# A change to a kernel

A Trainium2 kernel in Tile. Each change is traced through the code before it is run; then its result is given, and at the end why.

## The inputs

From the reference program:

~~~python
D_MODEL = 1024
BATCH = 1
SEQ = 1024
DEPTH = 2
BRANCH_W = D_MODEL // 2
N_BRANCHES = 3
POOL_WINDOWS = (2, 4, 8, 16)
POOL_GROUPS = 4
POOL_GROUP_W = BRANCH_W // POOL_GROUPS
RET_HEADS = 4
RET_HEAD_DIM = BRANCH_W // RET_HEADS
RET_CHUNK = 128
ROPE_BASE = 10000.0
RWKV_HEAD_DIM = 64
RWKV_HEADS = BRANCH_W // RWKV_HEAD_DIM
RWKV_W_LORA = 64
RWKV_A_LORA = 64
RWKV_SHIFT_W = 3 * BRANCH_W + RWKV_W_LORA + RWKV_A_LORA
IN_SPLIT_SIZES = (BRANCH_W, BRANCH_W, BRANCH_W, BRANCH_W, BRANCH_W, BRANCH_W,
                  RWKV_SHIFT_W, BRANCH_W, N_BRANCHES * D_MODEL)
D_IN = sum(IN_SPLIT_SIZES)
NORM_EPS = 1e-6
RET_NORM_EPS = 1e-5
RWKV_NORM_EPS = 64e-5
kernel_name = "hybrid_pool_retention_rwkv7_gated_parallel"
_drawn_inputs = setup_inputs
def setup_inputs(seed: int = 0) -> dict:
    key = jax.random.key(seed)
    ks = jax.random.split(key, 24)
    L, D, W = DEPTH, D_MODEL, BRANCH_W
    nrm = jax.random.normal
    f32 = jnp.float32
    return {
        "x": nrm(ks[0], (BATCH, SEQ, D), f32),
        "c": nrm(ks[1], (BATCH, D), f32),
        "positions": jnp.broadcast_to(jnp.arange(SEQ, dtype=jnp.int32), (BATCH, SEQ)),
        "norm_g": 1.0 + 0.05 * nrm(ks[2], (L, D), f32),
        "w_ada": 0.5 * D ** -0.5 * nrm(ks[3], (L, D, 3 * D), f32),
        "b_ada": 0.01 * nrm(ks[4], (L, 3 * D), f32),
        "w_in": D ** -0.5 * nrm(ks[5], (L, D, D_IN), f32),
        "pool_w": POOL_GROUP_W ** -0.5 * nrm(ks[6], (L, POOL_GROUPS, POOL_GROUP_W, POOL_GROUP_W), f32),
        "pool_scale": 1.0 + 0.1 * nrm(ks[7], (L, W), f32),
        "ret_norm_g": 1.0 + 0.05 * nrm(ks[8], (L, W), f32),
        "rwkv_shift_mu": jax.random.uniform(ks[9], (L, RWKV_SHIFT_W), f32),
        "rwkv_w0": jax.random.uniform(ks[10], (L, W), f32, -6.0, 1.0),
        "rwkv_w2": 0.5 * RWKV_W_LORA ** -0.5 * nrm(ks[11], (L, RWKV_W_LORA, W), f32),
        "rwkv_a0": 0.1 * nrm(ks[12], (L, W), f32),
        "rwkv_a2": 0.5 * RWKV_A_LORA ** -0.5 * nrm(ks[13], (L, RWKV_A_LORA, W), f32),
        "rwkv_k_k": 0.85 + 0.05 * nrm(ks[14], (L, W), f32),
        "rwkv_k_a": 1.0 + 0.05 * nrm(ks[15], (L, W), f32),
        "rwkv_r_k": 0.1 * nrm(ks[16], (L, RWKV_HEADS, RWKV_HEAD_DIM), f32),
        "rwkv_ln_w": 1.0 + 0.05 * nrm(ks[17], (L, W), f32),
        "rwkv_ln_b": 0.01 * nrm(ks[18], (L, W), f32),
        "w_branch": W ** -0.5 * nrm(ks[19], (L, N_BRANCHES, W, D), f32),
        "w_out": D ** -0.5 * nrm(ks[20], (L, D, D), f32),
        "final_g": 1.0 + 0.05 * nrm(ks[21], (D,), f32),
    }
def setup_inputs(seed=0):
    import zlib
    import numpy as np
    out = dict(_drawn_inputs(seed))
    spreads = {}
    factors = {'b_ada': 4.673,
     'pool_scale': 3.8,
     'ret_norm_g': 7.291,
     'rwkv_w2': 7.6,
     'rwkv_a0': 8.0,
     'rwkv_k_k': 4.199,
     'rwkv_k_a': 4.306,
     'rwkv_ln_w': 6.786,
     'rwkv_ln_b': 46.861}
    for name, (base, spread) in spreads.items():
        noise = np.random.default_rng([zlib.crc32(name.encode()), seed]).standard_normal(out[name].shape)
        drawn = base * np.exp(spread * noise) if base else spread * noise
        out[name] = __import__('jax').numpy.asarray(drawn.astype(out[name].dtype))
    for name, factor in factors.items():
        out[name] = (out[name] * factor).astype(out[name].dtype)
    return out
~~~

## The kernel

This version passes the check below. Parts that the changes do not touch are left out, as marked.

~~~python
import math
from collections import deque
from contextlib import ExitStack
import concourse.bass as bass
import concourse.tile as tile
from concourse import mybir
from concourse._compat import with_exitstack
F32 = mybir.dt.float32
F32R = mybir.dt.float32r
I32 = mybir.dt.int32
AF = mybir.ActivationFunctionType
ALU = mybir.AluOpType
PSUM = bass.MemoryType.PSUM
DRAM = bass.MemoryType.DRAM
P = 128
D = 1024
T = 1024
L = 2
W = 512
HF = 512
# ... lines 21 to 29 left out
_n = 0
# ... lines 31 to 34 left out
):
    VEC[_k] = _n
    _n += _c
NVEC = _n
CST = {}
_n = 0
# ... lines 41 to 43 left out
):
    CST[_k] = _n
    _n += _c
NCST = _n
# ... lines 48 to 64 left out
_n = 0
SHIFT, SCALE = {}, {}
for _c, _k in ((0, 1), (1, 1), (2, 1), (3, 1), (4, 2), (6, 2)):
    _o = sum(len(a[1]) for a in ADA)
    for _i in range(_k):
        SCALE[_c + _i], SHIFT[_c + _i] = _o + _i, _o + _k + _i
    ADA.append((_c, [8 + _c + _i for _i in range(_k)] + [_c + _i for _i in range(_k)], _n))
    _n += 4 * _k
for _c in (16, 20):
    ADA.append((_c, [_c + _i for _i in range(4)], _n))
# ... lines 75 to 98 stand in the diff
    def slot(tag, n, w=HF):
        def f(s, dt=F32):
            return tp.tile([P, w], dt, tag=tag, name=nm(s), bufs=n)
        return f
    t_rk = slot("rk", 4)
    t_lt = slot("lt", 4)
# ... lines 105 to 111 left out
    def mx(s):
        t = ps_m.tile([P, HF], F32, tag="mx", name=nm(s))
        if len(mxq) == 2:
            behind[t.name] = mxq.popleft()
        mxq.append(t.name)
        return t
    two = ps_c.tile([P, 2 * HF], F32, tag="two", name="two")
    turn = [0]
    def cyt():
        turn[0] ^= 1
        return two[:, turn[0] * HF : (turn[0] + 1) * HF]
    def hb(s):
        return hp_.tile([P, HF], F32R, tag="hb", name=nm(s))
    def r8(s):
        return rp.tile([P, 2048], F32, tag="r8", name=nm(s))
    cact = cp.tile([P, 8], F32, name="cact")
    nc.sync.dma_start(out=cact, in_=cvec)
    o = CST["bone"]
    cst = cp.tile([P, o], F32, name="cst")
    bone = cp.tile([P, P], F32R, name="bone")
# ... lines 132 to 136 left out
    for l in range(L):
        v = cp.tile([P, NVEC], F32, name=f"vec{l}")
        vec.append(v)
    fixed = cp.tile([P, 4], F32, name="fixed")
# ... lines 141 to 144 left out
    xst = cp.tile([P, P], F32, name="xst")
    nc.gpsimd.memset(xst, 0.0)
    mod = [cp.tile([P, 24], F32, name=f"mod{l}") for l in range(L)]
    acoef = [cp.tile([P, 8], F32, name=f"acoef{l}") for l in range(L)]
    omu = [cp.tile([P, 13], F32, name=f"omu{l}") for l in range(L)]
    oka = [cp.tile([P, 4], F32, name=f"oka{l}") for l in range(L)]
# ... lines 151 to 169 left out
    def cond_act():
        cth = sp.tile([P, 8], F32, tag="mn", name=nm("cth"))
# ... lines 172 to 175 left out
    def ada_load(l, g, slot_, ws, n):
        for _ in range(n):
            w = slot_("wada")
            nc.sync.dma_start(out=w, in_=w_ada[l, ADA[g][2] + len(ws)])
            ws.append(w)
    def ada(l, g, slot_, gap=2200, acc_=t_lt, ws=None):
        n = len(ADA[g][1])
        W_ = n * P
        acc = acc_("ada_acc")[:, 0:W_]
        late = ws is None
        ws = [] if late else ws
        part = acc if late else mx("ada_ps")[:, 0:W_]
        for kt in range(NKT):
            i, o = divmod(kt * W_, HF)
            if late and o == 0:
# ... lines 191 to 194 left out
            else:
                nc.vector.scalar_tensor_tensor(
                    part if kt < NKT - 1 else acc, w, cact[:, kt : kt + 1], part, op0=ALU.mult, op1=ALU.add
                )
            yield gap
        if late:
            yield wait(acc)
        ps = mx("adaps")
        for m in range(n):
            mmul(ps[:, m : m + 1], acc[:, m * P : (m + 1) * P], ones)
        ada_end(l, g, ps)
        yield
    def ada_end(l, g, ps):
        c, cols, _ = ADA[g]
        n = len(cols)
        p = sum(len(a[1]) for a in ADA[:g])
# ... lines 211 to 224 left out
    def rope_tables():
        yield 15000
        MAGIC = 12582912.0
        TWO_PI = 2.0 * math.pi
        cw, left = [], TWO_PI
        for _ in range(3):
            e = 2.0 ** (math.frexp(left)[1] - 8)
            cw.append(math.floor(left / e) * e)
            left -= cw[-1]
        cw.append(left)
        PI_F = 3.1415925
# ... lines 236 to 242 stand in the diff
            n = mi("nrot")
            for big in (4096.0, 1.0):
                nc.vector.tensor_scalar(n, ang, 1.0 / (TWO_PI * big), MAGIC, op0=ALU.mult, op1=ALU.add)
                nc.vector.tensor_scalar_sub(n, n, MAGIC)
                for cc in cw:
                    nc.vector.scalar_tensor_tensor(ang, n, -cc * big, ang, op0=ALU.mult, op1=ALU.add)
                yield 6000
            m = mi("over")
            nc.vector.tensor_scalar_add(n, ang, math.pi / 2)
            nc.vector.tensor_scalar(m, n, math.pi, -TWO_PI, op0=ALU.is_gt, op1=ALU.mult)
# ... lines 253 to 262 left out
    xd = [dp.tile([8, 2, P, HF], F32, name=f"xd{l}") for l in range(1)]
    gd = dp.tile([3, 8, 2, P, HF], F32, name="gd")
    hd = [dp.tile([8, 2, P, HF], F32, name=f"hd{l}") for l in range(L)]
    od = [dp.tile([3, 4, 2, P, HF], F32, name=f"od{l}") for l in range(L)]
    names = ("st", "norm", "post", "rwkv", "mix", "ada")
    lanes = {k: deque() for k in names}
# ... lines 269 to 312 stand in the diff
                    if x.space == PSUM:
# ... lines 314 to 320 stand in the diff
    def advance(k):
        q = lanes[k]
# ... lines 323 to 333 stand in the diff
        settle()
        names = [x.tensor.name if hasattr(x, "tensor") else x.name for x in aps]
        t = max(ready.get(n, 0.0) for n in names) + spare
        if len(mxq) == 2:
            t = max(t, ready.get(mxq[0], 0.0) + 600)
# ... lines 339 to 345 stand in the diff
        return max(0.0, t - clock[0])
    def side(*gens):
        q = [[clock[0], g] for g in gens]
        while q:
            e = min(q, key=lambda e: e[0])
            if e[0] > clock[0]:
                yield e[0] - clock[0]
                continue
            settle()
            try:
                dt = next(e[1])
            except StopIteration:
                q.remove(e)
                continue
            e[0] = max(e[0], clock[0]) + (dt or 0.0)
# ... lines 361 to 369 left out
    def pump():
        for k in names:
            while lanes[k] and due[k] <= clock[0] and advance(k):
                pass
    def drain(*ks):
        while any(lanes[k] for k in ks):
            for k in ks:
                if lanes[k]:
                    clock[0] = max(clock[0], due[k])
                    advance(k)
    def finish(k, task):
        while task in lanes[k]:
            clock[0] = max(clock[0], due[k])
            advance(k)
    def add(k, task):
        if not lanes[k]:
            due[k] = clock[0]
        lanes[k].append(task)
        return task
    def mmul(out, lhsT, rhs, start=True, stop=True, timed=False, **kw):
        n = rhs.free_size()
        fast = rhs.dtype == F32R
        settle()
        await_(out, *(() if timed else (lhsT, rhs)))
        m = lhsT.free_size()
        clock[0] += (n + 32) / 2.4 if fast else 2 * max(n, 1.6 * m - 92, m - 16) * 0.875
        return nc.tensor.matmul(out, lhsT=lhsT, rhs=rhs, start=start, stop=stop, **kw)
    def trans(out, in_, timed=False):
        settle()
        await_(out, *(() if timed else (in_,)))
        clock[0] += 109.0
# ... lines 401 to 411 left out
    def plan():
        for l in range(L):
            yield from ((l, it) for it in plan_layer(l))
    def plan_layer(l):
# ... lines 416 to 418 left out
        done = 0
        while done < 4 or prog.get((l, 3), 0) < 10 or pools:
            if done < 4 and prog.get((l, done), -1) >= 0:
                done += 1
                if done < 4:
                    yield from RW(done)
                yield from RT(done - 1)
            elif pools and 4 - len(pools) <= done and len(lanes["mix"]) < 2:
                yield from pools.popleft()
            elif 24 - len(gates) < EARLY[done]:
# ... lines 429 to 432 left out
        while lanes["rwkv"] or lanes["mix"]:
# ... lines 434 to 443 left out
    assert [next(planner)[1] for _ in range(3)] == FIRST
    wready = deque()
    def wprep(big=False):
# ... lines 447 to 470 left out
        for j in range(2):
            if t is not None:
                o = j * D
                hi, lo = t[:, o : o + HF].bitcast(F32R), t[:, o + HF : o + D].bitcast(F32R)
            else:
                hi = wp.tile([P, HF], F32R, tag="wh", name=nm("wh"), bufs=3)
                lo = wp.tile([P, HF], F32R, tag="wl", name=nm("wl"), bufs=3)
# ... lines 478 to 492 left out
    def acc_ps():
        return ps_a.tile([P, HF], F32, tag="acc", name=nm("acc"))
    def split(src, hi, lo, eng=nc.gpsimd):
        nc.scalar.copy(hi, src)
        eng.tensor_tensor(lo, src, hi.bitcast(F32), op=ALU.subtract)
    def sq_acc(acc, x, first, eng=nc.vector):
# ... lines 499 to 506 left out
        nc.gpsimd.tensor_tensor(x, x, mhalf.to_broadcast([P, x.free_size()]), op=ALU.pow)
    def rstd_task(accs, res, late=True):
        n = accs[0].free_size() // P
        ps = mx("ssps")
        for i, acc in enumerate(accs):
# ... lines 512 to 530 left out
    def norm_task(l, xs, acc, res, wait, late):
# ... lines 532 to 563 left out
    def affine_hi(l, kt, x, res, eng=None):
# ... lines 565 to 567 left out
        hi, lo = hb("hhi"), hb("hlo")
# ... lines 569 to 574 left out
        eng.tensor_tensor(r[1], x, r[0].bitcast(F32), op=ALU.subtract)
    def pool_task(l, g, u, sg):
        pw = [sp.tile([P, P], F32R, tag=f"pw{j}", name=nm("pw"), bufs=1) for j in range(2)]
# ... lines 578 to 582 left out
        for h in range(2):
            ux = u[h]
            cur, step = ux, 1
            while step < w:
                nxt = t_mo("pt")
                lo = 2 * step - 1
# ... lines 589 to 617 left out
    def layer_norm(y, n, w, eps, tile_, eng=nc.vector):
# ... lines 619 to 634 left out
        eng.tensor_tensor(yc3, yc3, var.unsqueeze(2).to_broadcast([P, n, w]), op=ALU.mult)
        return yc
    def ret_task(l, hd, qT, kT, vT, sg):
# ... lines 638 to 643 left out
        for h in range(2):
# ... lines 645 to 680 left out
            yield wait(sm, vt, *(x for x in R if x is not None), spare=1500)
            ops = mx("ro")
# ... lines 683 to 705 left out
    def rwkv_task(l, hp, kT, rT, vp, lt, lw):
# ... lines 707 to 809 left out
        def scores(h):
# ... lines 811 to 818 left out
            for q in range(2):
                c0 = 8 * h + 4 * q
                gps = [mx("g"), cyt()]
                for j in range(4):
                    for hd in range(2):
                        rows = slice(64 * hd, 64 * hd + 64)
# ... lines 825 to 846 left out
        def invert():
# ... lines 848 to 855 left out
            yield wait(two)
            M3, L3 = (x.rearrange("p (t s) -> p t s", s=32) for x in (M, Lo))
            tm = t_ri("tm")[0:64, :]
            for i in range(1, 31):
                n = 31 - i
                pr = tm[:, 0 : n * i].rearrange("p (t s) -> p t s", s=i)
                nc.vector.tensor_tensor(
                    pr,
                    L3[:, i + 1 :, i : i + 1].to_broadcast([64, n, i]),
                    M3[:, i : i + 1, 0:i].to_broadcast([64, n, i]),
                    op=ALU.mult,
                )
                nc.vector.tensor_tensor(M3[:, i + 1 :, 0:i], M3[:, i + 1 :, 0:i], pr, op=ALU.add)
# ... lines 869 to 873 left out
            start[0] = at(MT)
        def states():
            for q in range(4):
                yield wait(G, Z)
                ps = mx("av")
# ... lines 879 to 890 left out
        whole[1] = at(G)
        yield until(start[0] + 400)
        left = []
        for q in range(2):
            ps = mx("m1")
# ... lines 896 to 899 left out
            left.append(max(whole[1], at(MT)) + 300)
# ... lines 901 to 903 left out
        for q in range(2):
            yield max(until(left[q]), 1500.0)
            ps = mx("m2")
# ... lines 907 to 915 left out
        SS = [sp.tile([P, P], F32, tag="S", name=nm("S"), bufs=2) for _ in range(2)]
# ... lines 917 to 919 left out
        yout = []
        for c in range(16):
# ... lines 922 to 924 left out
                y = t_ri("y")
            S, Sn = SS[par], SS[1 - par]
            pcc = pc[:, c : c + 1]
            SP = sp.tile([P, P], F32, tag="SP", name=nm("SP"), bufs=1)
            nc.scalar.activation(SP, S, AF.Copy, scale=pcc)
# ... lines 930 to 943 stand in the diff
            for hd in range(2):
                cols = slice(64 * hd, 64 * hd + 64)
                u0 = (16 * hd + c) * P
                mmul(ch[0:65, cols], Gf[:, u0 + 64 : u0 + 129], xst[:, cols])
            nc.vector.tensor_copy(Z[0:64, c, :], ch[0:64, 0:P])
            yield wait(Z)
            mmul(ch[:, P : 2 * P], BKt[:, c, :], Z[:, c, :])
            for hd in range(2):
                rw = slice(64 * hd, 64 * hd + 64)
                nc.vector.scalar_tensor_tensor(
                    Sn[rw, rw], ch[rw, P + 64 * hd : P + 64 * hd + 64], pc[rw, c : c + 1], SP[rw, rw],
# ... lines 955 to 967 left out
            yout.append(nc.scalar.copy(y[64 * par : 64 * par + 64, o : o + P], cy[0:64, 0:P]).ins)
            yield wait(Sn)
            if c % 8 == 7:
                h = c // 8
                yn = layer_norm(y, 8, 64, RWKV_EPS, t_ri, nc.gpsimd)
                posts[l, hp, h] = add("post", rwkv_post(l, hp, h, yn, bvs[h]))
    def rwkv_post(l, hp, h, yn, bv):
        yield 6500
        yield wait(yn, spare=3000)
        ps = mx("yt")
# ... lines 978 to 983 left out
    def shift_evac(l, mui, ps, h, am_prev, dst):
# ... lines 985 to 987 left out
        if h == 0:
            nc.gpsimd.memset(dst[:, 0:1], 0.0)
            carry = sp.tile([P, 1], F32, tag="carry", name=nm("carry"), bufs=6)
# ... lines 991 to 999 left out
    def rotary(ps, h, dst):
        for i in (h, 2):
            if rope[i] is None:
# ... lines 1003 to 1005 left out
        lo, hi = ps[0:64, :], ps[64:128, :]
        t = mo("rot")
        nc.vector.tensor_tensor(dst, ps, rope[h], op=ALU.mult)
        nc.vector.scalar_tensor_tensor(t[0:64, :], hi, -1.0, sin, op0=ALU.mult, op1=ALU.mult)
        nc.vector.tensor_tensor(t[64:128, :], lo, sin, op=ALU.mult)
# ... lines 1011 to 1017 left out
    def lora_load(l):
        raw = wp.tile([P, W], F32, tag="wr", name=nm("lraw"), bufs=3)
        nc.sync.dma_start(out=raw, in_=lora_w[l])
        lw = [cp.tile([P, W], F32R, tag=f"lw{j}", name=nm("lw")) for j in range(2)]
        split(raw, *lw, nc.vector)
        return lw
    def silu2(s, ps):
# ... lines 1025 to 1030 stand in the diff
            d = mo("lt")
            ams["lora"] = shift_evac(l, 12, ps, h, ams.get("lora"), d)
            nc.scalar.activation(d[0:64, :], d[0:64, :], AF.Tanh)
            r = [t_lt("lt", F32R) for _ in range(2)]
            st.setdefault("lt", [None, None])[h] = r
            split(d, *r, nc.vector)
        elif kind in ("k", "r", "v"):
            i = item[1]
            mui = {"k": 0, "r": 4, "v": 8}[kind] + i
            if kind == "v":
                d = t_vp("vp")
            else:
                d = t_rk(kind)
            st.setdefault(item, [None, None])[h] = d
            ams[item] = shift_evac(l, mui, ps, h, ams.get(item), d)
            if kind == "v" and h == 1:
                st[("task", i)] = rwkv_task(l, i, st[("k", i)], st[("r", i)], st[("v", i)], st["lt"], lw)
                add("rwkv", st[("task", i)])
        elif kind == "wg":
            i = item[1]
            o = st.pop(("o", i, h))
# ... lines 1052 to 1055 left out
        elif kind == "gate":
# ... lines 1057 to 1059 left out
            store(gd[item[1], item[2], h], s)
        elif kind == "pu":
            u = t_mi("pu")
            pv = st.setdefault(item, [None, None])
# ... lines 1064 to 1069 left out
        elif kind in ("pg", "rg"):
            s = mi("silu")
            silu2(s, ps)
            st.setdefault(item, [None, None])[h] = s
            if h == 1:
                i = item[1]
                if kind == "pg":
                    add("mix", pool_task(l, i, st[("pu", i)], st[item]))
                else:
                    add("mix", ret_task(l, i, st[("rq", i)], st[("rk", i)], st[("rv", i)], st[item]))
        elif kind in ("rq", "rk"):
            d = mi(kind)
            st.setdefault(item, [None, None])[h] = d
            rotary(ps, h, d)
        elif kind == "rv":
            d = mi("rv")
            st.setdefault(item, [None, None])[h] = d
# ... lines 1087 to 1100 left out
    def xdma(h, *kts):
        for kt in kts:
            xt = (mi if h == 0 else t_ri if kt < 7 else t_rk)("x")
            nc.sync.dma_start(out=xt, in_=xT[kt, h])
            xin[h].append(xt)
# ... lines 1106 to 1115 left out
    def sums(h):
        ssp[h] = mx("ssps")
# ... lines 1118 to 1141 left out
    def affine(h, kt):
        x = xin[h][kt]
        b, a = mod[0][:, SHIFT[kt] : SHIFT[kt] + 1], acoef[0][:, kt : kt + 1]
        hi, lo = hb("hhi"), hb("hlo")
        nc.scalar.activation(hi, x, AF.Identity, bias=b, scale=a)
        nc.scalar.activation(x, x, AF.Identity, bias=b, scale=a)
        h_cur[h].append((hi, lo))
    def low(eng, h, kt):
        hi, lo = h_cur[h][kt]
        eng.tensor_tensor(lo, xin[h][kt], hi.bitcast(F32), op=ALU.subtract)
# ... lines 1152 to 1158 left out
    def wsp(j, *tiles):
        for i in tiles:
            o = j * D
            hi, lo = wbig[i][:, o : o + HF].bitcast(F32R), wbig[i][:, o + HF : o + D].bitcast(F32R)
# ... lines 1163 to 1174 left out
    with tc.manual_schedule(engines={ET.PE, ET.DVE, ET.Activation, ET.Pool}):
# ... lines 1176 to 1180 left out
        def both(kt, eng=None):
# ... lines 1182 to 1198 left out
        for g, n in ((2, 4), (3, 2)):
            for _ in range(n):
                w = wp.tile([P, HF], F32, tag=("wh", "wl")[_ % 2], name=nm("wada"), bufs=3)
# ... lines 1202 to 1210 left out
        normed(0, 2, 3, eng=G_)
# ... lines 1212 to 1215 left out
        normed(0, 4, eng=G_)
# ... lines 1217 to 1237 left out
        acc6[1] = [ps_c.tile([P, HF], F32, tag="ch", name=nm("acc")), cyt(), cyt()]
# ... lines 1239 to 1241 left out
        normed(0, 5, 6, eng=G_)
# ... lines 1243 to 1251 left out
        normed(0, 7, eng=G_)
# ... lines 1253 to 1262 left out
        normed(1, 4, eng=G_)
# ... lines 1264 to 1269 left out
        normed(1, 5, eng=G_)
# ... lines 1271 to 1274 left out
        normed(1, 6, 7, eng=V)
# ... lines 1276 to 1278 left out
        mms(1, 5, 2)
        both(6, V)
        both(7, V)
        wprep(True)
        wprep()
        mms(0, 6)
# ... lines 1285 to 1291 stand in the diff
    for i in range(3):
        evac(FIRST[i], acc6[0][i], 0)
    for i in range(3):
        evac(FIRST[i], acc6[1][i], 1)
    wprep()
    setup_rest()
    add("mix", rope_tables())
    late_ada = [(0, g) for g in (6, 7)] + [(1, g) for g in range(8)]
    for l in range(L):
# ... lines 1301 to 1314 left out
        if l:
            first = [wready.popleft() for _ in range(3)]
            assert [it for it, _ in first] == FIRST
            for h in range(2):
                finish("norm", ntask[h])
                for it, ws in first:
                    if h == 1 and it == first[0][0]:
                        wprep()
                    evac(it, in_tile(ws, h), h)
        while wready[0][0] != ("merge",):
            it, ws = wready.popleft()
            if ws is None:
                clock[0] = max(clock[0], min((due[k] for k in names if lanes[k]), default=0.0))
                pump()
                wprep()
                continue
            wprep()
            for h, ps in enumerate(in_tile2(ws)):
                evac(it, ps, h)
        wready.popleft()
        while wready[0][0][0] != "forms" and (lanes["rwkv"] or lanes["mix"]):
            it, ws = wready.popleft()
            if ws is None:
                clock[0] = max(clock[0], min(due[k] for k in names if lanes[k]))
                pump()
                wprep()
                continue
            wprep()
            for h, ps in enumerate(in_tile2(ws)):
                evac(it, ps, h)
        assert not lanes["rwkv"] and not lanes["mix"]
        gate_ada = []
        add("ada", iter([30000]))
        while late_ada:
            task = add("ada", ada(*late_ada.pop(0), t_lt))
            if len(gate_ada) < 2:
                gate_ada.append(task)
        TT = [[] for _ in range(4)]
        raws = []
        def load_h(kt, tile_):
            for k, h in ((kt, 0), (kt, 1), (kt + 4, 0), (kt + 4, 1)):
                x = (next(tile_) if kt == 2 else tile_)("traw")
                nc.sync.dma_start(out=x, in_=hd[l][k, h])
                raws.append(x)
        def form(f, room):
            sub = lambda o, x, y: nc.vector.tensor_tensor(o, x, y, op=ALU.subtract)
            for kt in range(4):
# ... lines 1362 to 1364 left out
                elif f == 1:
                    sub(b12, b22, b12)
                    sub(b22, b22, b11)
                elif f == 3:
                    sub(b21, b21, b22)
                x = (b11, b22, b12, b21)[f]
                hi, lo = room(kt)
                split(x, hi, lo, nc.vector if kt % 2 else nc.gpsimd)
                TT[f].append((hi, lo))
# ... lines 1374 to 1401 left out
        drain("post")
# ... lines 1403 to 1410 left out
        def wsplit(x):
            hi = wp.tile([P, HF], F32R, tag="wh", name=nm("wh"), bufs=3)
            lo = wp.tile([P, HF], F32R, tag="wl", name=nm("wl"), bufs=3)
# ... lines 1414 to 1460 left out
        def load_o(n, h):
# ... lines 1462 to 1464 left out
            for kt in range(4):
                o = mo("ol")
                nc.sync.dma_start(out=o, in_=od[l][n, kt, h])
                hi, lo = (x.bitcast(F32R) for x in at_[2 * kt : 2 * kt + 2])
# ... lines 1469 to 1537 left out
        while wready[0][0][0] != "out":
# ... lines 1539 to 1541 left out
            if it[0] == "wg":
                for h, ps in enumerate(in_tile2(ws)):
                    evac(it, ps, h)
            elif it[0] == "gate":
# ... lines 1546 to 1549 left out
            else:
                n, d0 = it[1], it[2]
                assert brs.popleft() == (n, d0)
                if (n, d0) == (1, 4):
                    next_o(2, 0)
                for d, h in [(d, h) for h in range(2) for d in (d0, d0 + 1)]:
# ... lines 1556 to 1562 left out
                    s = gates.pop((n, d, h))
# ... lines 1564 to 1568 left out
                    gs_free.append(gs_used.pop((n, d, h)))
                    merged[d][h] = m
                    if n == 2:
                        unsplit.append((d, h))
                    while unsplit and gleft[l] == 0:
                        d_, h_ = unsplit.popleft()
                        a, b = hb("mhi"), hb("mlo")
                        split(merged[d_][h_], a, b, nc.vector)
                        merged[d_][h_] = (a, b)
        if l:
            drain("ada")
        for task in gate_ada:
            finish("ada", task)
# ... lines 1582 to 1587 left out
        for part, (h, sl) in enumerate(parts):
            if sl.start == 0:
                xs = [None] * 8
                acc = t_rk("ssum")
            for i, d in enumerate(out_order(l, part)):
                it, ws = wready.popleft()
                assert it == ("out", d, part)
                last = (i, h) == (7, 1)
                while last and len(wready) < 3 and l + 1 < L:
                    wprep(big=True)
                if not last:
                    wprep()
                    if kept(l) and part:
                        while len(wready) < 2 and wready[-1][0][:2] != ("out", 7):
# ... lines 1602 to 1608 left out
                ps = acc_ps()[:, 0 : xr.free_size()]
# ... lines 1610 to 1617 left out
                if d == 7:
                    sq = mo("sq")[:, sl]
                    nc.vector.tensor_tensor(sq, xr, xr, op=ALU.mult)
                    if l + 1 == L:
                        warm = sp.tile([P, 4], F32, tag="rn", name=nm("warm"))[:, 0:1]
                        nc.scalar.activation(warm, acc[:, 0:1], AF.Sqrt)
                else:
                    sq_acc(acc[:, sl], xr, i == 0)
                if l + 1 == L:
                    nc.scalar.activation(xr, xr, AF.Copy, scale=vv(0, "final_g", d))
            if l + 1 < L:
                drain("ada")
                ntask[h] = add("norm", norm_task(l + 1, xs, [acc, sq], h_next[h], 2500 + 2500 * h, h))
            else:
# ... lines 1632 to 1637 stand in the diff
    arr = {}
    x = f("x").reshape(T, D)
    arr["xT"] = np.ascontiguousarray(x.T.reshape(8, P, 2, HF).transpose(0, 2, 1, 3))
    arr["cvec"] = np.ascontiguousarray(f("c").reshape(8, P).T)
    arr["pos"] = f("positions").reshape(1, T)
    col = lambda a, n: a.reshape(L, n, P).transpose(0, 2, 1)
# ... lines 1644 to 1652 left out
    arr["vecs"] = np.ascontiguousarray(np.concatenate([col(a, n) for a, n in parts], axis=2))
    c = np.zeros((P, NCST), np.float32)
    def put(k, a):
        c[:, CST[k] : CST[k] + a.shape[1]] = a
    p = np.arange(P)
    put("ident", np.eye(P, dtype=np.float32))
# ... lines 1659 to 1675 left out
    for _, cols, _ in ADA:
        n = len(cols)
        a = wa[..., cols, :].reshape(L, 2 * n, 4 // n, P, n * P)
        ws.append(a.transpose(0, 1, 3, 2, 4).reshape(L, 2 * n, P, HF))
# ... lines 1680 to 1688 left out
    for it in ITEMS:
        kind = it[0]
        if kind == "lora":
            a = tile8(np.concatenate([w_in[:, :, rw + 512 : rw + 576], w_in[:, :, rw + 1600 : rw + 1664]], axis=2))
        elif kind == "gate":
            o = gate0 + it[1] * D + it[2] * P
            a = tile8(w_in[:, :, o : o + P])
        elif kind == "br":
            o = it[2] * P
            a = w_br[:, it[1], :, o : o + 2 * P].reshape(L, 4, P, 2, P).transpose(0, 2, 3, 1, 4).reshape(L, P, D)
        elif kind == "out":
            a = tile8(w_out[:, :, it[1] * P : (it[1] + 1) * P])
        else:
            o = base[kind] + it[1] * P
            a = tile8(w_in[:, :, o : o + P])
        ws.append(a)
# ... lines 1705 to 1709 left out
_INS = ["xT", "cvec", "pos", "vecs", "consts", "w_ada", "w_all", "pool_w", "lora_w"]
def kernel(**inputs):
# ... lines 1712 to 1716 left out
    args = [
        nc.dram_tensor(f"in_{k}", arrays[k].shape, mybir.dt.from_np(arrays[k].dtype), kind="ExternalInput").ap()
        for k in _INS
    ]
    o = nc.dram_tensor("out_t", (8, 2, P, HF), F32, kind="ExternalOutput").ap()
    with tile.TileContext(nc) as tc:
        trunk_kernel(tc, *args, o)
# ... lines 1724 to 1726 left out
~~~

## The check

Each version is built for the chip and then run in the instruction-level simulator with its race detector on. The run must end, and the outputs must be finite and agree with the reference within bounds. A version can fail by a data race, a semaphore race, a deadlock, NaN or inf, wrong values, a read of memory that it has not written, or a refusal by the build. The simulator fills memory that was never written with NaN and refuses most reads of bytes that still belong to an earlier tile. Tile gives a tile its slot at its first write; tiles of one tag take their slots in the order in which the code first writes them, while other ready work may be reordered; a deadlock over slots is found when the kernel is built. The race detector takes semaphore waits and drains, with what follows from them, as order. Queue order serves between TensorE's matmuls and transposes, except in the row-tile case below; on another engine it does not order a compute instruction's write after an earlier compute instruction's read, whatever the distance. It also counts as data races, when nothing orders them, two engines on one PSUM bank and 32-partition quadrant, reads included; two matmuls from different row tiles of one tiling mode into one bank and quadrant; and two Pool instructions in which different Q7 cores both read or both write the same 16 partitions, the cores being counted from each operand's start partition. A wait on an engine's compute instruction covers its earlier compute instructions. Most reads of SBUF or PSUM bytes last written under another tensor's name are refused, padding included.

## Change 1, to the kernel above

~~~diff
--- before.py
+++ after.py
@@ -75,24 +75,321 @@
     _n += 8
 FIRST = [("lora",), ("k", 0), ("r", 0)]
 EARLY = (4, 6, 8, 10, 12)
+ORDER = ("PE", "DVE", "ACT", "POOL", "SP")
+NEXT = {"PE": 54, "DVE": 34, "ACT": 34, "POOL": 78, "SP": 60}
+BIAS = {"rwkv": -3000, "evac": -500, "post": -200, "ada": 1500}
+class Op:
+    __slots__ = (
+        "eng", "fn", "args", "kw", "outs", "ins_", "lane", "key", "n", "late", "allocs", "after", "free",
+        "left", "users", "ready", "start", "end", "occ", "dur", "inst", "no_dep", "own_dep", "idx",
+    )
+    @property
+    def ins(self):
+        return self
+class Proxy:
+    def __init__(self, log, eng, real):
+        self._log, self._eng, self._real = log, eng, real
+    def __getattr__(self, name):
+        real = getattr(self._real, name)
+        def f(*a, **k):
+            return self._log.call(self._eng, name, real, a, k)
+        return f
+class PoolProxy:
+    def __init__(self, log, pool, bufs, n=""):
+        self._log, self._pool, self._bufs, self._n = log, pool, bufs, n
+    def tile(self, shape, dt, tag=None, name=None, bufs=None):
+        t = self._pool.tile(shape, dt, **{k: v for k, v in (("tag", tag), ("name", name), ("bufs", bufs)) if v})
+        if tag is not None:
+            self._log.tag[t.tensor.name] = (self._n + tag, bufs or self._bufs)
+        return t
+def pieces(x):
+    ap = [tuple(d) for d in x.ap]
+    off = x.offset
+    if x.space == DRAM:
+        return (0, 1), [(off, off + sum((n - 1) * abs(s) for s, n in ap) + 1)]
+    (ps, pn), dims = ap[0], ap[1:]
+    row, col = divmod(off, ps) if ps else (x.start_partition, off)
+    dims = sorted((d for d in dims if d[0] and d[1] > 1), reverse=True)
+    width = 1
+    while dims and dims[-1][0] <= width:
+        s, n = dims.pop()
+        width += (n - 1) * s
+    at = [col]
+    for s, n in dims:
+        if len(at) * n > 64:
+            width += (n - 1) * s
+            continue
+        at = [a + i * s for a in at for i in range(n)]
+    if x.space == PSUM:
+        lo, hi = min(at) // HF, (max(at) + width - 1) // HF
+        return (0, P), [(lo * HF, (hi + 1) * HF)]
+    return (row, row + pn), sorted((a, a + width) for a in at)
+def meet(a, b):
+    if a[0][1] <= b[0][0] or b[0][1] <= a[0][0]:
+        return False
+    i = j = 0
+    x, y = a[1], b[1]
+    while i < len(x) and j < len(y):
+        if x[i][1] <= y[j][0]:
+            i += 1
+        elif y[j][1] <= x[i][0]:
+            j += 1
+        else:
+            return True
+    return False
+def covers(a, b):
+    return (
+        len(a[1]) == 1 and a[0][0] <= b[0][0] and b[0][1] <= a[0][1]
+        and a[1][0][0] <= b[1][0][0] and b[1][-1][1] <= a[1][0][1]
+    )
+class Log:
+    def __init__(self, nc, tc):
+        self.nc, self.tc = nc, tc
+        self.on = False
+        self.ops = []
+        self.tag = {}
+        self.acc = {}
+        self.lane = ""
+        self.vector = Proxy(self, "DVE", nc.vector)
+        self.scalar = Proxy(self, "ACT", nc.scalar)
+        self.gpsimd = Proxy(self, "POOL", nc.gpsimd)
+        self.tensor = Proxy(self, "PE", nc.tensor)
+        self.sync = Proxy(self, "SP", nc.sync)
+    def call(self, eng, name, real, a, k):
+        is_ap = lambda x: hasattr(x, "tensor") and hasattr(x, "ap")
+        aps = [x for x in a if is_ap(x)] + [v for q, v in k.items() if q != "out" and is_ap(v)]
+        if "out" in k:
+            outs, ins = [k["out"]], aps
+        else:
+            outs, ins = aps[:1], aps[1:]
+        o = Op()
+        o.eng, o.fn, o.args, o.kw, o.outs, o.ins_ = eng, real, a, k, outs, ins
+        o.lane, o.n, o.late, o.inst = self.lane, name, not self.on, None
+        o.no_dep = o.own_dep = None
+        o.after, o.free, o.allocs = {}, [], []
+        o.idx = len(self.ops)
+        reads = ins + (outs if name == "matmul" and k.get("start") is False else [])
+        for x, w in [(x, False) for x in reads] + [(x, True) for x in outs]:
+            if x.space == DRAM and x.tensor.name.startswith(("in_", "out_t")):
+                continue
+            r = pieces(x)
+            old = self.acc.setdefault(x.tensor.name, [])
+            keep = []
+            for p, pw, pr in old:
+                if (w or pw) and p is not o and meet(r, pr):
+                    o.after[p] = max(o.after.get(p, 0), 1)
+                    if w and covers(r, pr):
+                        continue
+                keep.append((p, pw, pr))
+            keep.append((o, w, r))
+            self.acc[x.tensor.name] = keep
+        self.ops.append(o)
+        if not self.on:
+            o.inst = real(*a, **k)
+        return o
+    def times(self, o):
+        out = o.outs[0]
+        n = max(x.free_size() for x in o.outs + o.ins_)
+        if o.eng == "PE":
+            m = o.args[1].free_size() if o.n == "transpose" else o.kw["lhsT"].free_size()
+            n = out.free_size()
+            rows = (o.args[1] if o.n == "transpose" else o.kw["lhsT"]).partition_size()
+            if o.n != "transpose" and o.kw["rhs"].dtype == F32R:
+                occ = 227 * n / 512 if n >= 256 else 120
+            else:
+                occ = max(n * 0.846, m * 0.8) + 3
+            if rows == 64 and out.partition_size() == P:
+                occ /= 2
+            return occ, occ + 190
+        if o.eng == "SP":
+            return 340, 2200
+        if o.eng == "ACT":
+            d = 215 + 0.75 * n + 45 * (len(o.ins_) - 1)
+            return d - 95, d
+        if o.eng == "POOL":
+            if o.n == "memset":
+                return 60 + n, 100 + n
+            if n <= 16:
+                d = (1650 if n > 4 else 1010) if len(o.ins_) > 1 else 190
+            else:
+                d = 190 + 2.15 * n
+            return d - 45, d
+        if o.n == "reciprocal":
+            d = 240 + 5.86 * n
+            return d - 80, d
+        if o.n == "transpose":
+            return 1960, 2030
+        if o.n == "tensor_tensor_scan":
+            return 185, 265
+        wide = [x for x in o.ins_ if x.free_size() == n]
+        d = 155 + 1.05 * n + 45 * (len(o.ins_) - len(wide))
+        if len(wide) < 2 and all(x.space != PSUM for x in o.ins_ + o.outs):
+            d = 170 + 0.62 * n
+        return d - 84, d
+    def plan(self):
+        ops = self.ops
+        todo = [o for o in ops if not o.late]
+        last = {}
+        slots, queue = {}, {}
+        seen = {}
+        for o in ops:
+            for x in o.ins_ + o.outs:
+                t = x.tensor.name
+                if t in self.tag:
+                    last.setdefault(t, []).append(o)
+                    if t in seen:
+                        if seen[t] is not o:
+                            o.after.setdefault(seen[t], 2)
+                    else:
+                        seen[t] = o
+                        tag, bufs = self.tag[t]
+                        if tag not in slots:
+                            slots[tag], queue[tag] = [0.0] * bufs, []
+                        if not o.late:
+                            o.allocs.append(t)
+                            queue[tag].append(t)
+        left = {}
+        owner = {}
+        for t, us in last.items():
+            held = us[0].late
+            us = {o for o in us if not o.late}
+            left[t] = len(us)
+            if held and us:
+                slots[self.tag[t][0]].pop()
+            for o in us:
+                owner.setdefault(o, []).append(t)
+        ends = {t: 0.0 for t in last}
+        for o in todo:
+            o.occ, o.dur = self.times(o)
+            o.key = o.idx + BIAS.get(o.lane, 0)
+            o.after = {p: v for p, v in o.after.items() if not p.late}
+            o.left = len(o.after)
+            o.users = []
+            o.ready = 0.0
+        for o in todo:
+            for p in o.after:
+                p.users.append(o)
+        cand = {e: [] for e in ORDER}
+        free = {e: 0.0 for e in ORDER}
+        parked = {}
+        dma = 0.0
+        def offer(o):
+            for t in list(o.allocs):
+                tag = self.tag[t][0]
+                q = queue[tag]
+                if tag == "mx":
+                    ok = slots[tag] and t == next(x for x in q if seen[x].lane == o.lane)
+                else:
+                    ok = len(slots[tag]) > q.index(t)
+                if not ok:
+                    parked.setdefault(tag, []).append(o)
+                    return
+                s = min(slots[tag])
+                slots[tag].remove(s)
+                q.remove(t)
+                o.allocs.remove(t)
+                o.ready = max(o.ready, s)
+                if q and parked.get(tag):
+                    again.append(tag)
+            cand[o.eng].append(o)
+        again = []
+        def retry():
+            while again:
+                tag = again.pop()
+                ps = sorted(parked.pop(tag, []), key=lambda o: o.key)
+                for o in ps:
+                    offer(o)
+        for o in todo:
+            if not o.left:
+                offer(o)
+        retry()
+        done = []
+        while len(done) < len(todo):
+            best = None
+            for e in ORDER:
+                if cand[e]:
+                    t = max(free[e], min(o.ready for o in cand[e]))
+                    if best is None or t < best[0]:
+                        best = t, e
+            assert best is not None, f"order stuck {len(done)} of {len(todo)}"
+            t, e = best
+            c = cand[e]
+            now = [o for o in c if o.ready <= t]
+            o = min(now, key=lambda o: o.key)
+            if e != "PE" and o.occ > 100:
+                soon = [h for h in c if h.lane == "rwkv" and h.key < o.key and t < h.ready < t + 0.7 * o.occ]
+                if soon:
+                    fits = [x for x in now if t + x.occ < min(h.ready for h in soon) + 100]
+                    if fits:
+                        o = min(fits, key=lambda o: o.key)
+                    else:
+                        o = min(soon, key=lambda h: h.ready)
+                        t = o.ready
+            c.remove(o)
+            o.start = t
+            free[e] = t + o.occ
+            o.end = t + o.dur
+            if e == "SP":
+                b = 4 * o.outs[0].partition_size() * o.outs[0].free_size()
+                dma = max(dma, t + 900) + b * 0.0032
+                o.end = max(t + 2050, dma + 900)
+            done.append(o)
+            for u in o.users:
+                gap = 0.0
+                if u.eng == "PE" and e == "PE":
+                    gap = o.occ - o.dur
+                elif u.eng == e != "SP":
+                    gap = 20
+                else:
+                    gap = 78 if u.eng == "POOL" else NEXT[e] if u.eng == "PE" else 36
+                if u.after[o] == 2:
+                    u.ready = max(u.ready, o.start)
+                else:
+                    u.ready = max(u.ready, o.end + gap)
+                u.left -= 1
+                if not u.left:
+                    offer(u)
+            for x in owner.get(o, ()):
+                ends[x] = max(ends[x], o.end + 60)
+                left[x] -= 1
+                if not left[x]:
+                    tag = self.tag[x][0]
+                    slots[tag].append(ends[x])
+                    again.append(tag)
+            retry()
+        return sorted(done, key=lambda o: (o.start, o.idx))
+    def emit(self):
+        for o in self.plan():
+            o.inst = o.fn(*o.args, **o.kw)
+            if o.no_dep is not None:
+                self.tc.declare_no_dep(o.inst.ins, o.no_dep.inst.ins, reason="reads the other bank of two")
+            if o.own_dep is not None:
+                self.tc.add_manual_dep(
+                    o.inst.ins,
+                    o.own_dep.inst.ins.name,
+                    mybir.DependencyInfo(mybir.DependencyClass.Sync, mybir.DependencyReason.DATA),
+                    reason="read the same bank of two",
+                )
 @with_exitstack
 def trunk_kernel(ctx, tc, xT, cvec, pos, vecs, consts, w_ada, w_all, pool_w, lora_w, out):
-    nc = tc.nc
-    cp = ctx.enter_context(tc.tile_pool(name="cp", bufs=1))
-    hp_ = ctx.enter_context(tc.tile_pool(name="hb", bufs=32))
-    wp = ctx.enter_context(tc.tile_pool(name="wp", bufs=2))
-    gp = ctx.enter_context(tc.tile_pool(name="gp", bufs=1))
-    rp = ctx.enter_context(tc.tile_pool(name="rp", bufs=4))
-    tp = ctx.enter_context(tc.tile_pool(name="tp", bufs=4))
-    sp = ctx.enter_context(tc.tile_pool(name="sp", bufs=2))
-    ps_a = ctx.enter_context(tc.tile_pool(name="psa", bufs=3, space=PSUM))
-    ps_m = ctx.enter_context(tc.tile_pool(name="psm", bufs=2, space=PSUM))
-    ps_c = ctx.enter_context(tc.tile_pool(name="psc", bufs=1, space=PSUM))
+    nc = Log(tc.nc, tc)
+    def pool(name, bufs, **kw):
+        return PoolProxy(nc, ctx.enter_context(tc.tile_pool(name=name, bufs=bufs, **kw)), bufs, "")
+    cp = pool("cp", 1)
+    hp_ = pool("hb", 32)
+    wp = pool("wp", 2)
+    gp = pool("gp", 1)
+    rp = pool("rp", 4)
+    tp = pool("tp", 4)
+    sp = pool("sp", 2)
+    ps_a = pool("psa", 3, space=PSUM)
+    ps_m = pool("psm", 2, space=PSUM)
+    ps_c = pool("psc", 1, space=PSUM)
     dp = ctx.enter_context(tc.tile_pool(name="dp", bufs=1, space=DRAM))
     uid = [0]
     def gtile(s):
         return gp.tile([P, 32 * P + 8], F32, tag="G", name=nm(s))
-    pin = tc.keep_in_program_order
+    pin = lambda o: o
     def nm(s):
         uid[0] += 1
         return f"{s}_{uid[0]}"
@@ -236,7 +533,7 @@
         for h in range(2):
             s = slice(h * HF, (h + 1) * HF)
             pi = t_mi("posi", I32)[:, 0:HF]
-            tc.keep_in_program_order(nc.sync.dma_start(out=pi, in_=pos[:, s].to_broadcast([P, HF])))
+            nc.sync.dma_start(out=pi, in_=pos[:, s].to_broadcast([P, HF]))
             ang = mi("ang")
             nc.vector.tensor_copy(ang, pi)
             nc.vector.tensor_scalar_mul(ang, ang, cs("freq"))
@@ -269,44 +566,36 @@
     due = {k: 0.0 for k in names}
     clock = [0.0]
     ET = mybir.EngineType
-    idle_at = {ET.DVE: 0.0, ET.Activation: 0.0, ET.Pool: 0.0}
+    idle_at = {"DVE": 0.0, "ACT": 0.0, "POOL": 0.0}
     ready = {}
     mxq = deque()
     behind = {}
     seen = [None]
-    def cost(i, e, ins, outs):
+    def cost(o):
+        ins, outs = o.ins_, o.outs
         n = max(x.free_size() for x in ins + outs)
-        if e == ET.Activation:
+        if o.eng == "ACT":
             return 215 + 0.75 * n + 90 * (len(ins) - 1)
-        if e == ET.Pool:
+        if o.eng == "POOL":
             return 1100 if n <= 16 and len(ins) > 1 else 260 + 2.1 * n
-        kind = type(i).__name__
-        if kind == "InstReciprocal":
+        if o.n == "reciprocal":
             return 225 + 5.86 * n
-        if "Transpose" in kind or getattr(i, "is_tensor_tensor_scan", False):
+        if o.n in ("transpose", "tensor_tensor_scan"):
             return 225 + 1.8 * n
         wide = [x for x in ins if x.free_size() == n]
         return 225 + (1.05 if len(wide) > 1 and all(x.space != PSUM for x in wide) else 0.9) * n
     def settle():
         if seen[0] is None:
             return
-        insts = nc.cur_bb.bb.instructions
-        for j in range(seen[0], len(insts)):
-            i = insts[j]
-            e = i.engine
-            if e not in idle_at and e != ET.PE and e != ET.SP:
-                continue
-            ins, outs = (
-                [b for b in (getattr(x, "bass_ap", None) for x in y) if b is not None] for y in (i.ins, i.outs)
-            )
-            if not outs:
-                continue
+        for j in range(seen[0], len(nc.ops)):
+            o = nc.ops[j]
+            e, ins, outs = o.eng, o.ins_, o.outs
             t = max([ready.get(x.tensor.name, 0.0) for x in ins] + [0.0])
             base = t if any(x.space == PSUM for x in ins) else clock[0]
-            if e == ET.PE:
+            if e == "PE":
                 t = clock[0] + 280
-            elif e != ET.SP:
-                c = cost(i, e, ins, outs)
+            elif e != "SP":
+                c = cost(o)
                 idle_at[e] = max(idle_at[e], base) + c
                 t = max(t + c, idle_at[e]) + 80
                 for x in ins:
@@ -314,7 +603,7 @@
                         ready[x.tensor.name] = max(ready.get(x.tensor.name, 0.0), t)
             for x in outs:
                 ready[x.tensor.name] = t
-        seen[0] = len(insts)
+        seen[0] = len(nc.ops)
     def await_(out, *ins):
         names = [x.tensor.name for x in ins] + [behind.pop(out.tensor.name, "")]
         clock[0] = max(clock[0], *(ready.get(n, 0.0) for n in names))
@@ -323,11 +612,13 @@
         if not q:
             return False
         settle()
+        was, nc.lane = nc.lane, k
         try:
             dt = next(q[0])
         except StopIteration:
             q.popleft()
             dt = 0.0
+        nc.lane = was
         due[k] = max(due[k], clock[0]) + (dt or 0.0)
         return True
     def wait(*aps, spare=0.0):
@@ -339,7 +630,7 @@
         return max(0.0, t - clock[0])
     def pace(limit=900.0):
         settle()
-        return max(0.0, idle_at[ET.DVE] - clock[0] - limit)
+        return max(0.0, idle_at["DVE"] - clock[0] - limit)
     def at(*aps):
         return clock[0] + wait(*aps)
     def until(t):
@@ -930,14 +1221,10 @@
             cy = cyt()
             sa = mmul(cy[:, 0:P], jt(AR, slice(0, P), c), S)
             if c:
-                tc.declare_no_dep(sa.ins, yout[-1], reason="reads the other bank of two")
+                sa.no_dep = yout[-1]
+                sa.after[yout[-1]] = 2
             if c > 1:
-                tc.add_manual_dep(
-                    sa.ins,
-                    yout[-2].name,
-                    mybir.DependencyInfo(mybir.DependencyClass.Sync, mybir.DependencyReason.DATA),
-                    reason="read the same bank of two",
-                )
+                sa.own_dep = yout[-2]
             nc.vector.tensor_tensor(xst[0:64, :], cy[64:128, 0:P], AV[:, c * P : (c + 1) * P], op=ALU.add)
             yield wait(xst)
             ch = ps_c.tile([P, HF], F32, tag="ch", name=nm("ch"))
@@ -1025,6 +1312,10 @@
         nc.scalar.activation(s, ps, AF.Tanh, scale=0.5)
         nc.vector.scalar_tensor_tensor(s, s, 1.0, ps, op0=ALU.add, op1=ALU.mult)
     def evac(item, ps, h):
+        nc.lane = "evac"
+        evac_(item, ps, h)
+        nc.lane = ""
+    def evac_(item, ps, h):
         l, st, ams, lw = L_
         kind = item[0]
         if kind == "lora":
@@ -1285,7 +1576,8 @@
         mms(0, 7)
         mms(1, 6)
         mms(1, 7)
-    seen[0] = len(nc.cur_bb.bb.instructions)
+    seen[0] = len(nc.ops)
+    nc.on = True
     add("st", store_all([(hd[0][kt, h], xin[h][kt]) for h in range(2) for kt in range(8)]))
     L_ = (0, {}, {}, [])
     L_[3].extend(lora_load(0))
@@ -1632,6 +1924,8 @@
                 add("norm", final_task(list(xs), [acc[:, sl], sq], h, sl))
         drain("norm", "st") if l + 1 == L else None
         h_cur = h_next
+    with tc.manual_schedule(engines={ET.PE, ET.DVE, ET.Activation, ET.Pool, ET.SP}):
+        nc.emit()
 def _pack(inputs):
     import numpy as np
     f = lambda k: np.ascontiguousarray(np.asarray(inputs[k]))
~~~

### Trace

1. Hunks in order.
- New classes: `Log` records each engine call, `Proxy` and `PoolProxy` wrap the engines and pools, and `pieces`, `meet` and `covers` compute overlaps. `plan` and `emit` list-schedule the recorded calls.
- Pools are wrapped with unchanged buffer counts: psa 3, psm 2, psc 1. `pin` becomes the identity.
- The `posi` DMA loses its program-order pin.
- `cost` and `settle` read `nc.ops` instead of the basic block.
- `advance` sets `nc.lane`. `pace` uses the key "DVE".
- In the chunk loop, the no-dep and manual-dep calls become fields on `sa`.
- `evac` sets a lane around `evac_`.
- `nc.on = True` follows the first manual block. At the end `nc.emit()` runs under a manual schedule that includes SP.

2. Two phases. `call` sets `o.late = not self.on` and runs `real` at once while `on` is false. The prologue is therefore issued as before, and its ops have an `inst`. After `nc.on = True` nothing is issued until `emit`. Could a later op be lost? `emit` iterates `plan()`, whose loop runs to `len(done) < len(todo)`, and `todo` is every op that is not late. `emit` stands outside the layer loop, after `drain("norm", "st")`, so all lanes that add ops are recorded by then.

3. Are dependences complete? For each AP, `old` holds earlier accesses of the same tensor name, and an edge is made where `(w or pw)` and `meet`. That gives read-after-write, write-after-read and write-after-write. An entry is dropped only if the new write covers it, and only after the edge is made. A later access meeting the dropped piece also meets the new write, so order follows transitively. Two reads get no edge. Either emission order is then legal as data, and Tile still sees the emitted sequence and makes its own semaphores and same-bank serialization from it.

4. Operands. `scalar_tensor_tensor(Sn[...], ch[...], pc[...], SP[...])` has the output first and the pointer scalar among the inputs. `activation(SP, S, AF.Copy, scale=pcc)` picks the scale up from `k.items()`. `dma_start(out=..., in_=...)` uses the `out` branch. `matmul(out, lhsT=..., rhs=..., start=...)` leaves `out` as the only positional AP. A keyword second output would be counted as an input, and no printed call has one. `S` is a whole tile handed to `mmul`, which takes `rhs.free_size()` and whose `await_` takes `x.tensor.name`, so a tile behaves as an AP there.

5. Does `pieces` miss an overlap? For SBUF `[P, HF]`: dims `(1,512)`, width 512, one piece. For a strided view such as `M3[:, i+1:, 0:i]` with s = 32, i = 1: the inner dimension has n = 1 and is dropped, leaving `(32, 30)`. Step 32 exceeds width 1, so the loop finds 30 pieces of width 1; since `M3` is a view of `two` in PSUM, they are then widened to whole banks. At i = 16 the loop finds 15 pieces of width 16, and at i = 30 one piece of width 30, before that widening. Where more than 64 pieces would arise the width grows by the whole span, which is conservative. For DRAM the whole span is taken. For PSUM the result is `(0, P)` and whole banks of `HF` columns. Every matmul in a bank of one tensor thus keeps its recorded order, including the first one, which the Trainium skill's PSUM page says clears written bits over the bank. Accumulation groups inside one bank of one tensor cannot swap.

6. `two` in the chunk loop. `cyt` flips the half, 512 fp32 each, so each half is one bank.
- c = 0: `yout` is empty, and neither field is set.
- c = 1: `sa.no_dep = yout[-1]`, the copy of chunk 0 in the other bank. `sa.after[yout[-1]] = 2`, so `sa` is ready no earlier than `o.start`.
- c = 2: `own_dep` is the copy of chunk 0, which read this same bank. `meet` also gives it an `after` of 1.
- c = 15: copies 14 and 13 in the same way.

Could value 2 overwrite a needed 1? `sa` writes one bank and reads `AR` and `S`. `yout[-1]` reads the other bank and writes `y`. No bytes are shared.

7. `emit` dereferences `o.no_dep.inst.ins`. Is that instruction emitted already? The list is sorted by `(o.start, o.idx)`. `sa.start >= copy.start`, and on a tie the copy has the smaller idx. For value-1 edges the ready time is `o.end + gap`. The only negative gap is PE to PE, `o.occ - o.dur = -190`, giving `start + occ`, which is still later than start. Every edge therefore points forward in the emitted list. `yout` holds Ops because `ins` returns `self`. The declared exception covers the same pair as before, and the same-bank copy keeps its semaphore edge.

8. Slots. `offer` gives a tile a slot when `len(slots[tag]) > q.index(t)`. With 4 free and indices 0, 1, 2, a tile at index 2 may go before index 0 and still leave room for both. A slot returns only when `left[x]` is 0, with time `end + 60`, so the new first write starts after every accessor of the old tile has started. In emitted order all of those accessors precede. Tile gives slots at first write in that emitted order, so its count cannot exceed the plan's.

9. Tiles alive across the phases: `held = us[0].late` with later users pops a slot. `ch` has one buffer, taken by `acc6[1][0]`. Its list goes from `[0.0]` to empty, then refills after the `evac` readers end. `two` is popped as well, and no other tile asks for its tag. A tile used only in the prologue leaves its slot counted as free, and all its accessors have been issued.

10. `mx` is the exception: the first waiting tile of each lane may take a slot, so lanes can overtake each other on two banks. Could both banks be held by readers that need an ordered tag blocked by an overtaken tile? `assert best is not None` would then stop the build. The consumers are mostly left out, so this cannot be traced to a cycle. `yield wait(...)` before each printed `mx(...)` places operands earlier in the record, which makes a hold short. The risk stays open, without a printed cycle.

11. Tags are keyed with `_n = ""`, so one tag in two pools would share a queue. Printed tags are `wh`, `wl`, `wr`, `S`, `SP`, `mn`, `rn`, `carry`, `hb`, `r8`, `G`, `acc`, `mx`, `two`, `ch`, `rk`, `lt`, `pw`, `lw`. None is printed in two pools.

12. Removed pins. `posi` is now emitted in the manual SP order, and its read by `tensor_copy(ang, pi)` is an edge. Other uses of `pin` are left out; Tile's own tracking still orders data in the prologue. SP issue order does not order DMA completion, as the Trainium skill's DMA page says. Store-then-load through `hd`, `od` or `gd` has an edge in the record, and Tile makes the completion wait.

13. Row tiles. `scores` runs `hd` over rows 0–63 and 64–127 with `gps = [mx("g"), cyt()]`, two different banks. The lines that pair them are left out. The order of the matmuls within one tensor's bank is unchanged, but separators from other lanes may move. Pool neighbours change too, and Tile sees that order. Nothing printed fails here.

14. Estimator changes. `settle` now skips nothing without outputs, and every recorded op has an output. These values steer the yields and `clock[0]`, and thereby the recording order. `times` keys `o.kw["lhsT"]` for matmul, which `mmul` always passes.

15. Weighing. Every edge is kept forward, banks are treated whole, and slots return only after the last user. The riskiest new access is `sa` overlapping the previous copy of `two`. It is closed by the flip in `cyt` and by `sa.own_dep = yout[-2]`. The remaining doubts are a stuck order through `mx` and the unseen lines. The forecast is that the version passes.

Verdict before the run: it passes the check (chance of passing: 70 in 100).

### Result

The version passed the check. It also gave the right result on a Trainium2 chip.

## Why change 1 passed

A near version deadlocked:

~~~text
DeadlockException: Deadlock detected!
Tile r_303_844 (needed by I-4360, InstMemset from kernel.py::362) is waiting for a slot of tag 'rk' of pool 'tp' (bufs=4); all of that tag's slots are held by k_126_667, k_292_833, r_128_669, x_17_154.
If the tiles on a line above must be live at the same time, raise bufs= for their tag or give some of them another tag.
  line 2015, in kernel: with tile.TileContext(nc) as tc:
~~~

From that version to this one:

~~~diff
--- before.py
+++ after.py
@@ -238,5 +238,8 @@
                 if t in self.tag:
                     last.setdefault(t, []).append(o)
-                    if t not in seen:
+                    if t in seen:
+                        if seen[t] is not o:
+                            o.after.setdefault(seen[t], 2)
+                    else:
                         seen[t] = o
                         tag, bufs = self.tag[t]
@@ -309,7 +312,5 @@
                     if best is None or t < best[0]:
                         best = t, e
-            if best is None:
-                for tag, ps in parked.items(): print(tag, len(slots[tag]), queue[tag][:4], [(o.idx,o.n,o.allocs,o.lane) for o in ps][:6], [(t,left[t]) for t in left if self.tag[t][0]==tag and t not in queue[tag] and left[t]][:10])
-                raise Exception("stuck")
+            assert best is not None, f"order stuck {len(done)} of {len(todo)}"
             t, e = best
             c = cand[e]
~~~

The easiest break is between the planner's slot accounting and Tile's. `plan` attaches a tile's allocation (`o.allocs.append(t)`) only to `seen[t]`, its first recorded op. Tile, by the stated rule, gives the slot at the first write actually emitted. `call` adds edges only where `meet` finds overlapping pieces. Two writes to disjoint pieces of one SBUF tile therefore get no edge between them.

`shift_evac` has such a partial write: `nc.gpsimd.memset(dst[:, 0:1], 0.0)`, with `dst` from `t_rk(kind)` for an r item. The lines around it are left out. Likely another op on `dst` was recorded first and writes other columns. Without an edge, the memset needed no planned slot and could be emitted early.

The near version's message fits. `r_303_844`, "needed by I-4360, InstMemset", waits for tag `rk` with 4 buffers, all held by `k_126_667`, `k_292_833`, `r_128_669` and `x_17_154`.

Here `o.after.setdefault(seen[t], 2)` makes every later non-late op on a tagged tile wait for the start of the non-late op that carries the allocation. The sort `(o.start, o.idx)` settles ties, since the first op has the smaller idx. No access is emitted before its planned slot. `setdefault` leaves an existing value 1, a real data edge, intact. The edge rule comes from the code, the slot rule from the stated check.

The trace in hindsight. Step 8 decided it, but only partly. It took the emitted "first write" to be the op that carries the planned slot and never quoted `o.after.setdefault(seen[t], 2)`, the line that makes this so. Step 3 asked whether dependences are complete and considered overlapping accesses and pairs of reads, not disjoint writes to one tile.

Step 10 is false in one sentence: `yield wait(...)` does not stand before each printed `mx(...)`. In `ada`, `mx("ada_ps")` has no yield before it, `sums` and `rstd_task` print none before `mx("ssps")`, and the first `mx("m1")` and both `mx("m2")` follow yields built on `until(...)`. The short hold it inferred is therefore not shown for every `mx` tile; the open risk it stated did not depend on that.

The passed build settles step 10's doubt for this program: neither the `order stuck` assertion nor a slot deadlock occurred. It also settles step 11's doubt about shared tag names as far as building goes. Step 12 on the other `pin` uses and step 13 on the pairing of matmuls in `scores` rested on left-out lines; the simulator run and the separate chip result found no fault there.

To carry over. When a change reorders recorded ops by byte overlap and books a tile's slot on its first recorded op, check that every other op on that tile, partial writes to disjoint bytes included, is ordered after that op. Tile allocates at the first write emitted.
